# A change to a kernel

A Trainium2 kernel in raw Bass. Each change is traced through the code before it is run; then its result is given, and at the end why.

## The inputs

From the reference program:

~~~python
D_MODEL = 1024
BATCH = 1
SEQ = 256
DEPTH = 2
D_MIX = D_MODEL
HEAD_DIM = 64
RET_HEADS = 4
RET_WIDTH = RET_HEADS * HEAD_DIM
RET_CHUNK = 128
ROPE_BASE = 10000.0
NSA_HEADS = 8
NSA_KV_HEADS = 2
NSA_GROUP = NSA_HEADS // NSA_KV_HEADS
NSA_WIDTH = NSA_HEADS * HEAD_DIM
NSA_KV_WIDTH = NSA_KV_HEADS * HEAD_DIM
CMP_LEN = 32
CMP_STRIDE = 16
SEL_LEN = 64
N_SELECT = 16
WINDOW = 512
NSA_QBLOCK = 64
N_BRANCH = 3
FORCE_SCORE = 1.0e4
LRU_WIDTH = D_MIX - RET_WIDTH - NSA_WIDTH
LRU_BLOCKS = 4
LRU_BLOCK_DIM = LRU_WIDTH // LRU_BLOCKS
CONV_WIDTH = 4
LRU_C = 8.0
DEEPNORM_ALPHA = (2.0 * DEPTH) ** 0.25
DEEPNORM_BETA = (8.0 * DEPTH) ** -0.25
LN_EPS = 1e-5
IN_SIZES = (RET_WIDTH,) * 4 + (NSA_WIDTH,) + (NSA_KV_WIDTH,) * 6 + (NSA_WIDTH, NSA_HEADS * N_BRANCH, LRU_WIDTH, LRU_WIDTH)
D_IN = sum(IN_SIZES)
IN_SPLIT_POINTS = tuple(int(v) for v in np.cumsum(IN_SIZES)[:-1])
N_MIXERS = 2
DSW_GROUPS = ((128, 1), (512, 4), (2048, 16))
DSW_N_GROUPS = len(DSW_GROUPS)
def setup_inputs(seed=0):
    out = dict(first_inputs(seed))
    for name, value in second_inputs(seed + 1).items():
        if name != "x":
            out[name + "_2"] = value
    return out
def setup_inputs(seed=0):
    import zlib
    import numpy as np
    out = dict(_drawn_inputs(seed))
    spreads = {}
    factors = {'nsa_cmp_pos': 4.6,
     'lru_conv_b': 4.727,
     'lru_b_a': 8.0,
     'lru_b_x': 8.0,
     'norm_mix_2': 6.167,
     'norm_ffn_2': 3.516,
     'a_q_gain_2': 8.0,
     'a_k_gain_2': 8.0,
     'b_q_gain_2': 8.0,
     'b_k_gain_2': 8.0}
    for name, (base, spread) in spreads.items():
        noise = np.random.default_rng([zlib.crc32(name.encode()), seed]).standard_normal(out[name].shape)
        drawn = base * np.exp(spread * noise) if base else spread * noise
        out[name] = __import__('jax').numpy.asarray(drawn.astype(out[name].dtype))
    for name, factor in factors.items():
        out[name] = (out[name] * factor).astype(out[name].dtype)
    return out
~~~

## The kernel

This version passes the check below. Parts that the changes do not touch are left out, as marked.

~~~python
import math
from contextlib import ExitStack
import numpy as np
import concourse.bass as bass
from concourse import mybir
S = 256
TT = S // 128
D = 1024
KD = D // 128
HD = 64
LAYERS = 2
D_IN = 3352
# ... lines 13 to 16 left out
NEG = -1.0e30
# ... lines 18 to 23 left out
def shape_constants():
# ... lines 25 to 33 left out
    causal = np.where(c <= 128 + p, 0.0, NEG)
# ... lines 35 to 47 left out
    for kind, ok in enumerate([(dist >= 0) & (dist <= 128), (dist >= 0) & (dist % 4 == 0),
                               (dist >= 0) & (dist % 16 == 0), dist >= 0]):
        hot[bucket, kind, np.arange(384)] = 1.0
        hot[32, kind] = np.where(ok, 0.0, NEG)
    f = lambda a: np.ascontiguousarray(a, dtype=np.float32)
    return {"c_rope": f(rope), "c_decay": f(decay), "c_causal": f(causal), "c_cmp_mask": f(cmp_mask),
            "c_cmp_any": f(cmp_any), "c_head_of": f(head_of), "c_half_of": f(half_of), "c_hot": f(hot),
            "c_ident": f(np.eye(128)), "c_rep": f(rep)}
def build(nc, dram, out):
    F = mybir.dt.float32
# ... lines 58 to 104 left out
        before = sum(d["last"] for d in BLOCKS[:b])
# ... lines 106 to 126 left out
    with ctx:
        def sb(name, shape, dt=F):
            return ctx.enter_context(nc.sbuf_tensor(name, shape, dt))
        def sem(name):
            return ctx.enter_context(nc.semaphore(name))
# ... lines 132 to 138 left out
        ident = sb("ident", [128, 128])
        rope = sb("rope", [128, 2, TT, HD // 2])
        decay = sb("decay", [128, RET_HEADS, S])
        causal = sb("causal", [128, S])
# ... lines 143 to 220 left out
        ps = [ctx.enter_context(nc.psum_tensor(f"ps{i}", [128, 512], F)) for i in (0, 1)]
        ps23 = ctx.enter_context(nc.psum_tensor("ps23", [128, 1024], F))
        ps4, ps5, ps6, ps7 = [ctx.enter_context(nc.psum_tensor(f"ps{i}", [128, 512], F)) for i in (4, 5, 6, 7)]
# ... lines 224 to 226 left out
        bias_vec = nc.dram_tensor("bias_vec", [4, 16, 384], F, kind="Internal").ap()
# ... lines 228 to 231 left out
        acc_ready = sem("acc_ready")
        acc_free = [sem("acc_free0"), sem("acc_free1")]
# ... lines 234 to 311 left out
        def t_bank(ph, u, g):
            return (ps4, ps5, ps[0])[g] if ph == 2 else tr_bank[u % 2]
        def stage_plan(ph, p):
            first = p < 2
            b23 = (ps4, ps5) if first else (ps[0], ps[1])
# ... lines 317 to 334 left out
        def _(sp):
# ... lines 336 to 351 left out
        def _(pool):
# ... lines 353 to 372 left out
            pool.dma_start(ident[:, :], dram["c_ident"]).then_inc(ident_in, 16)
# ... lines 374 to 377 left out
            with nc.allow_non_contiguous_dma(reason="vectors of one element per partition"):
                pool.dma_start(hot[0:33], dram["c_hot"]).then_inc(hot_in, 16)
                pool.dma_start(relb[0:32, :], dram["rel_bias_2"]).then_inc(relb_in, 16)
                for dst, src in ((rope, "c_rope"), (decay, "c_decay"),
                                 (causal, "c_causal"), (cmp_mask, "c_cmp_mask"), (cmp_any, "c_cmp_any"),
# ... lines 383 to 432 left out
        def _(pe):
# ... lines 434 to 442 left out
            def tokens(b, half, ks):
# ... lines 444 to 446 left out
                o = ps[bank(b, half)][:, 0:n]
# ... lines 448 to 469 left out
            def features(b, j, halfway=None, before_last=None):
# ... lines 471 to 473 left out
                for f in range(4):
# ... lines 475 to 480 left out
                    o = ps[f // 2][:, (f % 2) * S:(f % 2) * S + S]
# ... lines 482 to 512 left out
            def gemms(name, count=None, halfway=None, after={}):
                for i, b in enumerate(blocks(name)[:count]):
# ... lines 515 to 533 left out
            def residual_acts(name, part):
                for t in range(TT):
                    pe.wait_ge(acc_free[t], free_count(last_block[name]) + part)
                    for i in (2 * part, 2 * part + 1):
                        for k in (0, 1):
                            mm = pe.transpose(act_bank[i][:, 128 * (2 * k + t):128 * (2 * k + t) + 128],
                                              x[:, t, 128 * (2 * i + k):128 * (2 * i + k) + 128], ident[:, :])
                        if t == TT - 1:
                            mm.then_inc(at_ps, 1)
            def normalized_acts(l, t):
                pe.wait_ge(ln_norm, TT * l + t + 1)
                for k in range(KD):
                    mm = pe.transpose(act_bank[2 * t + k // 4][:, 128 * (k % 4):128 * (k % 4) + 128],
                                      x[:, t, 128 * k:128 * k + 128], ident[:, :])
                    if k % 4 == 3:
                        mm.then_inc(at_ps, 1)
            def transpose_acts(a, src, kts, chunks=None):
                for i in range(kts // 2) if chunks is None else chunks:
                    if a == X0 and i % 2 == 0:
                        pe.wait_ge(x_in[i // 2], 16)
                    if a in (Y0, Y1):
                        pe.wait_ge(y_ready, 2 * (a == Y1) + (2 if i == 2 else 1))
                    if a in (DSW_Y, MOBA_Y):
                        pe.wait_ge(o_free, UNIT0[2 if a == DSW_Y else 3] // 4 + i + 1)
                    for q in range(4):
                        k, t = 2 * i + q // 2, q % 2
                        mm = pe.transpose(bank_of(a, i)[:, 128 * q:128 * q + 128],
                                          src[:, t, 128 * k:128 * k + 128], ident[:, :])
                    mm.then_inc(at_ps, 1)
            def retention_transposes(l):
                pe.wait_ge(rot_done, l + 1)
                for c in range(2):
                    for q in range(4):
                        p, t = q // 2, q % 2
                        mm = pe.transpose(tr_bank[c][:, 128 * q:128 * q + 128],
                                          rot[:, t, 256 * c + 128 * p:256 * c + 128 * p + 128], ident[:, :])
                    mm.then_inc(stg_ps, 1)
            def retention_scores(l, heads):
                pe.wait_ge(stg_a, STG0[l] // 2 + 4)
                pe.wait_ge(stg_d, STG0[l] // 2 + 4)
                for h in heads:
                    p, e = h // 2, 64 * (h % 2)
                    q = ret_T[e:e + 64, p, :]
                    k = ret_T[e:e + 64, 2 + p, :]
                    o = ps23[:, 512 * (h % 2):512 * (h % 2) + 384]
                    if h >= 2:
                        pe.wait_ge(rs_sb, RET_HEADS * l + h - 1)
                    pe.matmul(o[:, 0:S], k[:, 0:128], q[:, :], start=True, stop=True)
                    pe.matmul(o[:, S:384], k[:, 128:256], q[:, 128:256], start=True, stop=True).then_inc(rs_ps, 1)
            def retention_output(l):
                pe.wait_ge(cmp_o_used, l + 1)
                for h in range(RET_HEADS):
                    pe.wait_ge(rs_sb, RET_HEADS * l + h + 1)
                    v = lambda t: proj[:, t, COL["rv"] + 64 * h:COL["rv"] + 64 * h + 64]
                    o1 = ps6[:, 128 * h + 64:128 * h + 128]
                    pe.matmul(o1, ret_P[:, h, 128:256], v(0), start=True, stop=False)
                    pe.matmul(o1, ret_P[:, h, 256:384], v(1), start=False, stop=True)
                    mm = pe.matmul(ps6[:, 128 * h:128 * h + 64], ret_P[:, h, 0:128], v(0), start=True, stop=True)
                mm.then_inc(ro_ps, 1)
            def unit(ph, u, what):
                kind = ("nsa", "nsa", "dsw", "moba")[ph]
                gu = UNIT0[ph] + u
                parts = 3 if kind == "dsw" else 1
                if kind == "nsa":
                    br, h = u // 8, u % 8
                    e = 64 * (h // 4)
                    q = [nT[e:e + 64, h % 4, :]]
                    k = [nT[e:e + 64, 8 + br, :]]
                    c0 = COL[("nvs", "nvw")[br]] + e
                    v = [lambda t: proj[:, t, c0:c0 + 64]]
                    P, PT, slots = nsa_P, nsa_PT, 2
                else:
                    p, e = u // 2, 64 * (u % 2)
                    q = [stage[e:e + 64, p % 2, 2 * g, :] for g in range(parts)]
                    k = [stage[e:e + 64, p % 2, 2 * g + 1, :] for g in range(parts)]
                    if kind == "dsw":
                        v = [lambda t, g=g: qkv[:, t, 512 * (6 + g) + 64 * u:512 * (6 + g) + 64 * u + 64] for g in range(3)]
                    else:
                        v = [lambda t: qkv[:, t, 2048 + 64 * u:2048 + 64 * u + 64]]
                    P, PT, slots = big_P, big_PT, 4
                if what == "scores":
                    if kind == "dsw":
                        if u >= 1:
                            pe.wait_ge(ttr_done, gu)
                        for g in range(3):
                            pe.matmul(ps23[:, S * g:S * g + S], q[g][:, 128:256], k[g][:, :], start=True, stop=True)
                        for g in range(3):
                            mm = pe.matmul(ps7[:, 128 * g:128 * g + 128], q[g][:, 0:128], k[g][:, 0:128], start=True, stop=True)
                    else:
                        if u >= 2:
                            pe.wait_ge(ttr_done, gu - 1)
                        elif kind == "nsa":
                            pe.wait_ge(rs_sb, RET_HEADS * ph + 3 + u)
                        o = ps23[:, 512 * (u % 2):512 * (u % 2) + 384]
                        pe.matmul(o[:, 0:S], q[0][:, 128:256], k[0][:, :], start=True, stop=True)
                        mm = pe.matmul(o[:, S:384], q[0][:, 0:128], k[0][:, 0:128], start=True, stop=True)
                    mm.then_inc(s_ready, 1)
                if what == "transposes":
                    pe.wait_ge(p_ready, gu + 1)
                    for g in range(parts):
                        at = (S * g, S * g + 128, S * parts + 128 * g)
                        for i in range(3):
                            mm = pe.transpose(t_bank(ph, u, g)[:, 128 * i:128 * i + 128],
                                              P[:, u % 2, at[i]:at[i] + 128], ident[:, :])
                        mm.then_inc(t_ready, 1)
                if what == "output":
                    quad = gu // 4
                    o = ps6 if kind == "dsw" else (ps7, ps6)[quad % 2]
                    if u % 4 == 0 and kind == "dsw":
                        pe.wait_ge(o_free, quad)
                    elif u % 4 == 0 and quad >= 2:
                        pe.wait_ge(o_free, quad - 1)
                    if kind == "nsa" and u == 4:
                        pe.wait_ge(ro_used, ph + 1)
                    c = PCH0[ph] + parts * u
                    for g in range(parts):
                        engine, n = emptied_by(ph, u, g)
                        pe.wait_ge({"a": pt_a, "d": pt_d}[engine], n)
                    sl = lambda g: PT[:, (c - PCH0[ph] + g) % slots, :]
                    at = 128 * (u % 4)
                    for g in range(parts):
                        pe.matmul(o[:, at + 64:at + 128], sl(g)[:, 0:128], v[g](0), start=g == 0, stop=False)
                        pe.matmul(o[:, at + 64:at + 128], sl(g)[:, 128:256], v[g](1), start=False, stop=g == parts - 1)
                    for g in range(parts):
                        mm = pe.matmul(o[:, at:at + 64], sl(g)[:, 256:384], v[g](0), start=g == 0, stop=g == parts - 1)
                    if u % 4 == 3:
                        mm.then_inc(o_ready, 1)
            def stage_pair(ph, p):
                if p == 0:
                    pe.wait_ge(qk_norm, (6, 10)[ph - 2])
                plan = stage_plan(ph, p)
                for i, (bank, gs, c) in enumerate(plan):
                    if p < 2 and i >= 2:
                        s = STG0[ph] + len(plan) * p + i - 2
                        pe.wait_ge((stg_a, stg_d)[c], s // 2 + 1)
                    for j, g in enumerate(gs):
                        c0 = 512 * (3 * c + g) + 128 * p if ph == 2 else 1024 * c + 128 * p
                        for t in range(2):
                            at = S * j + 128 * t
                            mm = pe.transpose(bank[:, at:at + 128], qkv[:, t, c0:c0 + 128], ident[:, :])
                    mm.then_inc(stg_ps, 1)
            def staged(ph, p):
                s = STG0[ph] + len(stage_plan(ph, p)) * (p + 1)
                pe.wait_ge(stg_a, s // 2)
                pe.wait_ge(stg_d, s // 2)
            def attention_start(ph):
                unit(ph, 0, "scores")
                unit(ph, 1, "scores")
            def first_scores(ph):
                staged(ph, 0)
                unit(ph, 0, "scores")
            def second_scores(ph):
                unit(ph, 1, "scores")
                stage_pair(ph, 1)
            def attention(ph, units, hooks={}):
                pairs = units // 2 if ph >= 2 else 0
                if ph >= 2:
                    for half in range(2):
                        pe.wait_ge(acc_free[half], free_count(FIRST[("dswo", "mobao")[ph - 2]]))
                for u in range(units):
                    if pairs and u % 2 == 0 and u // 2 + 1 < pairs:
                        staged(ph, u // 2 + 1)
                    unit(ph, u, "transposes")
                    if u + 2 < units:
                        unit(ph, u + 2, "scores")
                    if pairs and u % 2 and (u + 3) // 2 < pairs:
                        if ph == 2:
                            for g in range(3):
                                engine, n = emptied_by(ph, u, g)
                                pe.wait_ge({"a": pt_a, "d": pt_d}[engine], n)
                        stage_pair(ph, (u + 3) // 2)
                    if u == units - 2 and ph != 2:
                        transpose_acts(Y_OF[ph], y, 0, (0,))
                    if u == units - 1:
                        transpose_acts(Y_OF[ph], y, 0, (1,) if ph != 2 else (0,))
                    unit(ph, u, "output")
                    if u in hooks:
                        hooks[u]()
            def nsa_transposes(l, chunks):
                s0 = STG0[l]
                before = FIRST[f"in{l}"] + (3 if chunks[-1] < 5 else 4)
                for half in range(2):
                    pe.wait_ge(acc_free[half], free_count(before))
                if l == 0:
                    pe.wait_ge(vec_sb, 1)
                for c in chunks:
                    if c == 2:
                        pe.wait_ge(k_dup_done, l + 1)
                    if c == 5:
                        pe.wait_ge(stg_d, s0 // 2 + 2)
                    for q in range(4 if c < 4 else 2):
                        i, t = q // 2, q % 2
                        if c < 2:
                            src = proj[:, t, COL["nq"] + 128 * (2 * c + i):COL["nq"] + 128 * (2 * c + i) + 128]
                        elif c < 4:
                            src = k_dup[:, c - 2, t, i, :]
                        else:
                            src = proj[:, t, COL[("nks", "nkw")[c - 4]]:COL[("nks", "nkw")[c - 4]] + 128]
                        mm = pe.transpose(nsa_bank[c][:, 128 * q:128 * q + 128], src, ident[:, :])
                    mm.then_inc(stg_ps, 1)
            def compress(l):
                pe.wait_ge(consts_in, 16 * 8)
                pe.wait_ge(cmp_blk, 2 * l + 2)
                for v in range(2):
                    for m in range(16):
                        mm = pe.matmul(ps23[0:32, 512 * v:512 * v + 64], blk[:, v, m, :], cw[:, v, m, :], start=m == 0, stop=m == 15)
                mm.then_inc(cmp_raw, 1)
            def compressed_operands(l):
                pe.wait_ge(cmp_tok, l + 1)
                pe.transpose(ps23[:, 0:32], k_c2[0:32].rearrange("p c n -> p (c n)"), ident[0:32, 0:32])
                pe.matmul(ps23[:, 512:576], rep[:, :], v_c[0:32], start=True, stop=True).then_inc(cmp_kv, 1)
            def compressed_scores(l):
                pe.wait_ge(cmp_kv_used, l + 1)
                for t in range(TT):
                    for p in range(4):
                        mm = pe.matmul(ps7[:, 128 * t + 32 * p:128 * t + 32 * p + 32],
                                       nT[:, p, 128 * t:128 * t + 128],
                                       k_bd.rearrange("p g n -> p (g n)"), start=True, stop=True)
                mm.then_inc(cmp_s, 1)
            def compressed_transposes(l):
                pe.wait_ge(cmp_p, l + 1)
                for t in range(TT):
                    mm = pe.transpose(ps4[:, 128 * t:128 * t + 128], cmp_L[:, 128 * t:128 * t + 128], ident[:, :])
                mm.then_inc(cmp_t, 1)
            def compressed_output(l):
                pe.wait_ge(cmp_pt, l + 1)
                for t in range(TT):
                    mm = pe.matmul((ps6, ps7)[t][:, :], cmp_PT[:, 128 * t:128 * t + 128],
                                   v_bd.rearrange("p h n -> p (h n)"), start=True, stop=True)
                mm.then_inc(cmp_o, 1)
            def hybrid(l):
                gemms(f"in{l}", 3)
                b = FIRST[f"in{l}"] + 4
                part(b - 1, 0)
                nsa_transposes(l, (0, 1, 2, 3, 4))
                part(b - 1, 1)
                part(b, 0)
                nsa_transposes(l, (5,))
                compress(l)
                part(b, 1)
                compressed_operands(l)
                part(b + 1, 0)
                compressed_scores(l)
                retention_transposes(l)
                part(b + 1, 1)
                retention_scores(l, (0, 1))
                compressed_transposes(l)
                part(b + 2, 0)
                compressed_output(l)
                retention_scores(l, (2, 3))
                part(b + 2, 1, before_last=lambda: attention_start(l))
                retention_output(l)
                attention(l, 16, {5: lambda: lru(l)})
            def lru(l):
                pe.wait_ge(small_in, SMALL)
                pe.wait_ge(lru_xc, 2 * l + 2)
                for half in range(2):
                    pe.wait_ge(acc_free[half], free_count(FIRST[f"out{l}"]))
                for i in range(2):
                    for c in range(2):
                        mm = pe.matmul(ps[i][:, S * c:S * c + S], gate_w[:, l, i, c, :],
# ... lines 795 to 815 left out
        def _(act):
# ... lines 817 to 831 left out
            def take(b, half):
# ... lines 833 to 840 left out
                if d["use"] == "proj":
                    dst = proj if d["name"].startswith("in") else qkv
                    if dst is proj and d["c0"] == COL["nq"]:
                        act.activation(dst[:, half, d["c0"]:d["c0"] + n].rearrange("p (j g d) -> p g j d", j=4, g=2),
                                       ps[at].rearrange("p (g j d) -> p g j d", j=4, g=2), ACT.Copy).then_inc(acc_free[at], 1)
                    else:
                        act.activation(dst[:, half, d["c0"]:d["c0"] + n], ps[at][:, 0:n], ACT.Copy,
                                       scale=1.0 if dst is proj else rstd[:, 0, half:half + 1]).then_inc(acc_free[at], 1)
                if d["use"] == "qk":
# ... lines 850 to 852 left out
                    act.activation(qkv[:, half, d["c0"]:d["c0"] + n], ps[at][:, :], ACT.Copy)
                    act.activation(sq[i % 2][:, half, :], ps[at][:, :], ACT.Square).then_inc(acc_free[at], 1)
                if d["use"] == "lru":
                    act.activation(lru_T[:, 2 * half:2 * half + 2, :].rearrange("p c n -> p (c n)"), ps[at][:, :], ACT.Copy).then_inc(acc_free[at], 1)
                if d["use"] == "relu2":
# ... lines 858 to 861 left out
                    act.activation(y[:, 0, 512 * (g % 2):512 * (g % 2) + 512], ps[at][:, :], ACT.Relu).then_inc(acc_free[at], 1)
# ... lines 863 to 895 left out
            def gemms(name, count=None, begin=None, also={}):
                for i, b in enumerate(blocks(name)[:count]):
# ... lines 898 to 946 left out
            def units(ph, n, hooks={}, start=None):
                kind = ("nsa", "nsa", "dsw", "moba")[ph]
                parts = 3 if kind == "dsw" else 1
                P, PT, slots = (nsa_P, nsa_PT, 2) if kind == "nsa" else (big_P, big_PT, 4)
# ... lines 951 to 1005 left out
            def hybrid(l):
# ... lines 1007 to 1033 left out
                units(l, 16, start="both")
# ... lines 1035 to 1038 left out
                units(l, 16, {5: lambda: splits(b + 2, 1), 6: lambda: [lru_gates(l, i) for i in range(3)], 8: lambda: lru_decay(l),
                              10: lambda: lru_root(l), 13: lambda: lru_operand(l)})
            def lru_gates(l, step):
                if step < 2:
                    act.wait_ge(lru_z, l + 1)
                    for c in range(2):
                        act.activation(lru_w[:, 1 + step, c, :], ps[step][:, S * c:S * c + S], ACT.Tanh,
# ... lines 1046 to 1087 left out
            gemms("dsw", begin=lambda: square_sums(0), also={(7, 0): lambda: units(2, DSW_HEADS, start="stage"), (7, 1): lambda: units(2, DSW_HEADS, start="first"),
                                                             (8, 0): lambda: units(2, DSW_HEADS, start="second")})
            units(2, DSW_HEADS)
# ... lines 1091 to 1094 left out
            gemms("moba", also={(0, 0): lambda: residual_rest(MOBA_U, 1, 2), (4, 1): lambda: units(3, MOBA_HEADS, start="stage"),
                                (5, 0): lambda: units(3, MOBA_HEADS, start="first"), (5, 1): lambda: units(3, MOBA_HEADS, start="second")})
            units(3, MOBA_HEADS)
# ... lines 1098 to 1102 left out
        def _(dve):
# ... lines 1104 to 1127 left out
            def take(b, half):
# ... lines 1129 to 1133 left out
                if d["use"] in ("deepnorm", "residual"):
                    dve.wait_ge(acc_ready, ready(b, half))
                    r = x[:, half, d["c0"]:d["c0"] + n]
                    if d["use"] == "deepnorm":
                        dve.scalar_tensor_tensor(out=r, in0=r, scalar=ALPHA, in1=ps[at][:, 0:n],
                                                 op0=ALU.mult, op1=ALU.add).then_inc(acc_free[at], 1)
                    else:
                        w = rstd[:, 1, half:half + 1] if d["name"].startswith("down") else 1.0
                        dve.scalar_tensor_tensor(out=r, in0=ps[at][:, 0:n], scalar=w, in1=r,
# ... lines 1143 to 1199 left out
            def gemms(name, count=None, begin=None, also={}):
                for i, b in enumerate(blocks(name)[:count]):
# ... lines 1202 to 1259 left out
            def units(ph, n, hooks={}, start=None):
                kind = ("nsa", "nsa", "dsw", "moba")[ph]
                parts = 3 if kind == "dsw" else 1
                P, PT, slots = (nsa_P, nsa_PT, 2) if kind == "nsa" else (big_P, big_PT, 4)
# ... lines 1264 to 1272 left out
                def logits(u):
# ... lines 1274 to 1277 left out
                    if kind == "nsa":
                        m1, m0 = causal[:, :], causal[:, 128:256]
                    else:
                        bu = u + (DSW_HEADS if kind == "moba" else 0)
# ... lines 1282 to 1284 left out
                    if kind == "dsw":
                        s1, s0 = ps23[:, 0:w1].rearrange("p (g n) -> p g n", g=3), ps7[:, 0:384].rearrange("p (g n) -> p g n", g=3)
                        o0 = P[:, u % 2, w1:w1 + 384].rearrange("p (g n) -> p g n", g=3)
                    else:
                        s1, s0 = [ps23[:, 512 * (u % 2) + a:512 * (u % 2) + b] for a, b in ((0, S), (S, 384))]
                        o0 = P[:, u % 2, S:384]
                        if kind == "moba":
                            m1, m0 = spread(bias_T[:, bu % 2, 255:256], [(-1, S)]), spread(bias_T[:, bu % 2, 127:128], [(-1, 128)])
                    o1 = P[:, u % 2, 0:w1]
                    if kind == "dsw":
# ... lines 1295 to 1304 left out
                def quad_output(u0):
# ... lines 1306 to 1309 left out
                    o = (ps6 if kind == "dsw" else (ps7, ps6)[quad % 2]).rearrange("p (h d) -> p h d", d=HD)
                    if kind == "nsa":
# ... lines 1312 to 1442 left out
            def hybrid(l):
# ... lines 1444 to 1471 left out
                units(l, 16, start="both")
# ... lines 1473 to 1477 left out
                units(l, 16, {0: norm[0], 1: norm[1], 2: lambda: lru_conv(l, 0), 3: lambda: lru_conv(l, 1), 4: norm[2],
# ... lines 1479 to 1493 left out
            def lru_gate(l):
                (xc, th_r, *_), (xf, _, ti, _, _, _, tg) = lru_views()
# ... lines 1496 to 1501 left out
            def lru_square(l):
                _, (_, _, _, af, tf, rf, _) = lru_views()
# ... lines 1504 to 1506 left out
            def lru_scan(l, c):
                (_, _, _, a, t, res, _), (_, _, ti, _, tf, rf, tg) = lru_views()
# ... lines 1509 to 1514 left out
            def lru_operand(l):
                _, (_, _, _, _, _, rf, _) = lru_views()
# ... lines 1517 to 1576 left out
            gemms("dsw", begin=lambda: rms(0), also={(7, 0): lambda: units(2, DSW_HEADS, start="stage"), (7, 1): lambda: units(2, DSW_HEADS, start="first"),
                                                     (8, 0): lambda: units(2, DSW_HEADS, start="second")})
            units(2, DSW_HEADS)
# ... lines 1580 to 1583 left out
            gemms("moba", also={(0, 0): lambda: residual_rest(MOBA_U, 1, 2), (4, 1): lambda: units(3, MOBA_HEADS, start="stage"),
                                (5, 0): lambda: units(3, MOBA_HEADS, start="first"), (5, 1): lambda: units(3, MOBA_HEADS, start="second")})
            units(3, MOBA_HEADS)
# ... lines 1587 to 1590 left out
def kernel(**inputs):
# ... lines 1592 to 1595 left out
    for name, a in [(n, inputs[n]) for n in PARAMS] + list(shape_constants().items()):
        a = np.ascontiguousarray(a)
        arrays[f"in_{name}"] = a
        dram[name] = nc.dram_tensor(f"in_{name}", a.shape, mybir.dt.from_np(a.dtype), kind="ExternalInput").ap()
    out = nc.dram_tensor("out_0", (1, S, D), mybir.dt.float32, kind="ExternalOutput").ap()
# ... lines 1601 to 1603 left out
~~~

## The check

Each version is built for the chip and then run in the instruction-level simulator with its race detector on. The run must end, and the outputs must be finite and agree with the reference within bounds. A version can fail by a data race, a semaphore race, a deadlock, NaN or inf, wrong values, a read of memory that it has not written, or a refusal by the build. The simulator fills memory that was never written with NaN and refuses most reads of bytes that still belong to an earlier tile.

## Change 1, to the kernel above

~~~diff
--- before.py
+++ after.py
@@ -625,6 +625,8 @@
                         elif kind == "nsa":
                             pe.wait_ge(rs_sb, RET_HEADS * ph + 3 + u)
                         o = ps23[:, 512 * (u % 2):512 * (u % 2) + 384]
+                        for _ in range(2 if kind == "nsa" else 1):
+                            pe.matmul(o[:, 0:S], ident[:, :], causal[:, :], start=True, stop=True)
                         pe.matmul(o[:, 0:S], q[0][:, 128:256], k[0][:, :], start=True, stop=True)
                         mm = pe.matmul(o[:, S:384], q[0][:, 0:128], k[0][:, 0:128], start=True, stop=True)
                     mm.then_inc(s_ready, 1)
~~~

### Trace

1. There is one hunk, in `unit(ph, u, "scores")`, non-dsw branch. After `o = ps23[:, 512 * (u % 2):512 * (u % 2) + 384]` it adds `pe.matmul(o[:, 0:S], ident[:, :], causal[:, :], start=True, stop=True)`, issued twice for nsa and once for moba. It touches SBUF `ident` and `causal`, and columns 0 to 255 of one `ps23` bank. No semaphore changes.

2. Operands. `ident` is [128, 128] fp32 and `causal` is [128, S] = [128, 256] fp32, both from `sb(...)`, whose default dtype is F. The contraction is 128, the output is 128 partitions by 256 columns, 1024 bytes. For u = 0 the bytes are 0 to 1023 of the first bank; for u = 1, columns 512 to 767, which start the second bank. Each output stays in one 2 KiB bank. The Trainium skill's PSUM page sets that limit, and TensorE reads SBUF and writes PSUM here. The new name `_` is local to `unit`, and `causal` comes from the enclosing scope. The operands are legal.

3. Has `causal` landed before PE reads it? The pool queue loads it in the list beginning `for dst, src in ((rope, "c_rope"), (decay, "c_decay"), (causal, "c_causal")`. The increment line is left out. `shape_constants` returns ten arrays; `c_ident` and `c_hot` have `ident_in` and `hot_in`, leaving rope, decay, causal, cmp_mask, cmp_any, head_of, half_of and rep: eight. `compress(l)` has `pe.wait_ge(consts_in, 16 * 8)`, 128, which equals all eight loads complete. In `hybrid(0)`, `compress(0)` is issued before `attention_start(0)`, which holds the first new read. PE has already met that wait for nsa layer 0, layer 1 and moba. The full count also rules out the case where a different load's increments satisfy a partial wait.

4. Has `ident` landed? It is loaded with `then_inc(ident_in, 16)`; the PE wait on it is in left-out lines. `nsa_transposes` and `retention_transposes` read all of `ident` earlier in `hybrid`, so the new read adds no earlier use.

5. Could a later writer of `causal` now meet a PE read? The DVE lines shown only read it: `m1, m0 = causal[:, :], causal[:, 128:256]`. Moba replaces the masks with `bias_T` but prints no write to `causal`. Simultaneous SBUF reads of `causal` by PE and DVE do not conflict. No printed line writes it after the load.

6. Is the destination bank free, nsa? Layer 0, u = 0: `pe.wait_ge(rs_sb, RET_HEADS * ph + 3 + u)` waits for 3, so heads 0, 1 and 2 have been emptied; bank 0 held heads 0 and 2. For u = 1 it waits for 4, covering head 3 in bank 1. In layer 1 the values are 7 and 8. Middle, layer 0, u = 7: gu = 7 if `UNIT0[0]` is 0, the wait is for 6, so units 0 to 5 are done, and unit 5 was the previous user of bank 1. Last, u = 15: the wait is 14, covering unit 13. All these waits stand before the new matmuls on PE.

7. Moba: u = 0 and u = 1 have no wait inside `unit`; `staged(3, 0)` comes before u = 0, and the rest of the ordering is upstream. Does the extra matmul start an access sooner or reach further than the old one? The old first matmul writes exactly `o[:, 0:S]` at the same place in the queue, so the new footprint is contained in it. The earlier readers of that bank must come before it just as before the old first matmul. For u = 2 the wait is `ttr_done >= gu - 1`, again ahead of the addition.

8. Does the junk survive? The new product is `causal` itself, 0 or -1e30, finite; products with identity zeros are signed zero. The real matmul then writes the same 256 columns on all 128 partitions with `start=True`, which clears the bits and overwrites instead of adding. The second real matmul writes columns 256 to 383 with its own `start=True`. Neither has a pending partial sum to lose. The Trainium skill's TensorE page says MATMULs start and complete in program order, so junk cannot land after the scores.

9. Can the reader see junk? DVE is released by `mm.then_inc(s_ready, 1)`, and `mm` is still the last real matmul. The loop does not rebind `mm`, so counts remain one per unit. With in-order completion, that increment follows the two junk writes and the first real write. No wait was added, hence no new cycle.

10. Weighing: the riskiest new access is the PE read of `causal`, closed by `pe.wait_ge(consts_in, 16 * 8)`; the bank write is closed by the `rs_sb` and `ttr_done` waits ahead of it. The forecast is unchanged values and extra PE time. What remains open includes the left-out DMA list and moba's upstream waits.

Verdict before the run: it passes the check (chance of passing: 95 in 100).

### Result

The version passed the check. It also gave the right result on a Trainium2 chip.

## Why change 1 passed

A near version failed with a data race:

~~~text
PsumBankConflict: PSUM bank conflict (core 0): PE WRITE(ps0) and the earlier Activation READ(ps0) both use PSUM bank 0, partitions 0-31, and nothing orders them: the earlier instruction is Activation instruction #49 and engine PE is only synchronized with Activation instructions through #47.
Prior Instruction I-6495 : ACT Activation wait:S[acc_ready]>=13 out=[dt.float32@area_set+16432:[[19008, 128], [1, 512]]] in=[dt.float32@ps0_set:[[512, 128], [1, 512]], 0, 1, 0] func=ActivationFunctionType.Copy  update:S[acc_free0]++1
[cut]
~~~

From that version to this one:

~~~diff
--- before.py
+++ after.py
@@ -626,4 +626,6 @@
                             pe.wait_ge(rs_sb, RET_HEADS * ph + 3 + u)
                         o = ps23[:, 512 * (u % 2):512 * (u % 2) + 384]
+                        for _ in range(2 if kind == "nsa" else 1):
+                            pe.matmul(o[:, 0:S], ident[:, :], causal[:, :], start=True, stop=True)
                         pe.matmul(o[:, 0:S], q[0][:, 128:256], k[0][:, :], start=True, stop=True)
                         mm = pe.matmul(o[:, S:384], q[0][:, 0:128], k[0][:, 0:128], start=True, stop=True)
@@ -686,7 +688,4 @@
                 unit(ph, 1, "scores")
                 stage_pair(ph, 1)
-            def filler(count):
-                for _ in range(count):
-                    pe.matmul(ps[0][:, 0:S], ident[:, :], causal[:, :], start=True, stop=True)
             def attention(ph, units, hooks={}):
                 pairs = units // 2 if ph >= 2 else 0
@@ -697,5 +696,4 @@
                     if pairs and u % 2 == 0 and u // 2 + 1 < pairs:
                         staged(ph, u // 2 + 1)
-                    filler((1, 1, 0, 1)[ph])
                     unit(ph, u, "transposes")
                     if u + 2 < units:
@@ -711,6 +709,4 @@
                     if u == units - 1:
                         transpose_acts(Y_OF[ph], y, 0, (1,) if ph != 2 else (0,))
-                    if u < units - 2:
-                        filler((1, 1, 0, 1)[ph])
                     unit(ph, u, "output")
                     if u in hooks:
~~~

The added matmuls write `o[:, 0:S]` in `ps23`, exactly the columns that the next real matmul overwrites with `start=True`. The riskiest point is that PSUM write. For nsa, `pe.wait_ge(rs_sb, RET_HEADS * ph + 3 + u)` (u below 2) and `pe.wait_ge(ttr_done, gu - 1)` stand before it. Moba's first two units have no wait inside `unit`, so their order comes from upstream. `mm` is still the last real matmul, and the Trainium skill's TensorE page has MATMULs completing in program order, so `s_ready` means the junk is gone. `causal` is finite, and `consts_in` at 16 * 8 is met in `compress` first.

The near version put the same product in `ps[0]` through `filler`. In its own lines `attention` waits on `acc_free` only under `if ph >= 2:`, so for nsa nothing there orders the first `filler` after the ACT Copy that drains `ps0`. The message shows that pair: PE WRITE(ps0) against an ACT Copy that increments `acc_free0`, with PE synchronized only through #47, not #49. The first `filler` of nsa layer 0 is likely. Removing `filler` and its calls moves the work into a bank already released. The deciding rule, two engines on one bank and quadrant need an order, comes from the message and the PSUM page.

The trace in hindsight. The forecast was right. Steps 6, 8 and 9 decided it: waits ahead of the write, overwriting by `start=True`, and an unmoved increment. Recounting gives `rs_sb` 3 and 4 in layer 0, 7 and 8 in layer 1, and `ttr_done` 6 at u = 7 and 14 at u = 15. Step 3 infers eight loads from ten constants while the increment line is left out; steps 4, 5, 6 and 7 also lean on left-out waits, readers or upstream order. The pass settles these doubts for the simulator, and the chip run gave right values. No step weighed the full 128-row junk matmul followed by a 64-row one in the same bank; the chip result shows no harm.

To carry over. When throwaway matmuls are added to a raw Bass kernel, check that their PSUM target is a bank whose last reader on another engine PE has already waited for, and that a `start=True` matmul overwrites all their columns before the reader's semaphore rises.
